# A change to a kernel

A Trainium2 kernel in Tile. Each change is traced through the code before it is run; then its result is given, and at the end why.

## The reference

~~~python
import numpy as np
def setup_inputs():
    return {
        "x": np.random.randn(8192, 8192).astype(np.float32),
    }
def reference(x: np.ndarray) -> np.ndarray:
    a, b = np.split(x, 2, axis=-1)
    return a * (1 / (1 + np.exp(-b)))
import numpy as _np_drawn
_drawn = setup_inputs
def setup_inputs():
    _np_drawn.random.seed(32211537)
    return _drawn()
~~~

## The kernel

This version passes the check below.

~~~python
from contextlib import ExitStack
import concourse.bass as bass
import concourse.tile as tile
from concourse import mybir
from concourse._compat import with_exitstack
def _tiles(ctx, tc, x, out):
    nc = tc.nc
    P = nc.NUM_PARTITIONS
    DEP = mybir.DependencyInfo(mybir.DependencyClass.Sync, mybir.DependencyReason.DATA)
    fp32 = mybir.dt.float32
    SIG = mybir.ActivationFunctionType.Sigmoid
    n_rows, n_cols = x.shape
    half = n_cols // 2
    R = 2
    SLOTS = 2
    n_tiles = n_rows // (P * R)
    x_g = x.rearrange("(g p h r) m -> g h p (r m)", p=P, h=2, r=R)
    out_g = out.rearrange("(g p h r) m -> g h p (r m)", p=P, h=2, r=R)
    pool = ctx.enter_context(tc.tile_pool(name="io", bufs=1))
    xs = [pool.tile([P, R * n_cols], fp32, name=f"x_sb{k}") for k in range(SLOTS)]
    os = [pool.tile([P, R * half], fp32, name=f"o_sb{k}") for k in range(SLOTS)]
    whole = [(0, 8)]
    rows = [(0, 4), (4, 8)]
    cut = half // 16 * 3
    few_and_most = [(0, 8, 0, cut), (0, 8, cut, half)]
    fourths = [(k, k + 2, k % 4 * half // 4, (k % 4 + 2) * half // 4) for k in range(0, 8, 2)]
    loads = [whole] * n_tiles
    works = [few_and_most] * n_tiles
    stores = [whole] * n_tiles
    behind = [0] * n_tiles
    loads[0] = stores[0] = rows
    works[0] = works[-1] = fourths
    stores[-1] = [(0, 4), (4, 6), (6, 8)]
    behind[-1] = 1
    def meet(a, b):
        return a[0] < b[1] and b[0] < a[1]
    traced = [[] for _ in range(SLOTS)]
    load_of, mul_of, store_of = {}, {}, {}
    def place(i, ins, *needs):
        kept = {n.ins.name for n in needs}
        for e in traced[i % SLOTS]:
            if e.ins.name not in kept:
                tc.declare_no_dep(ins.ins, e.ins, reason="follows from the waits that are kept")
        traced[i % SLOTS].append(ins)
        tc.keep_in_program_order(ins)
        return ins
    def load(i):
        for lo, hi in loads[i]:
            c = slice(lo * n_cols // 4, hi * n_cols // 4)
            free = [m for w, m in mul_of.get(i - SLOTS, []) if meet(w, (lo, hi))]
            ins = nc.sync.dma_start(out=xs[i % SLOTS][:, c], in_=x_g[i // 2, i % 2, :, c])
            load_of.setdefault(i, []).append(((lo, hi), place(i, ins, *free)))
    def store(i, lo, hi):
        c = slice(lo * half // 4, hi * half // 4)
        ins = nc.scalar.dma_start(out=out_g[i // 2, i % 2, :, c], in_=os[i % SLOTS][:, c])
        done = [m for w, m in mul_of[i] if meet(w, (lo, hi))]
        store_of.setdefault(i, []).append(((lo, hi), place(i, ins, *done)))
    def work(i, lo, hi, near, far):
        rows = xs[i % SLOTS].rearrange("p (r h m) -> p r h m", r=R, h=2)
        packed = os[i % SLOTS].rearrange("p (r m) -> p r m", r=R)
        r, c = slice(lo // 4, (hi + 3) // 4), slice(near, far)
        b = rows[:, r, 1, c]
        landed = [s for w, s in load_of[i] if meet(w, (lo, hi))]
        gone = [s for w, s in store_of.get(i - SLOTS, []) if meet(w, (lo, hi))]
        by_sigmoid = 0 < i < n_tiles - 1
        needs = [*landed, *(gone if by_sigmoid else ())]
        sig = place(i, nc.scalar.activation(out=b, in_=b, func=SIG), *needs)
        engine = nc.gpsimd if far == cut and i > 1 else nc.vector
        mul = engine.tensor_mul(out=packed[:, r, c], in0=rows[:, r, 0, c], in1=b)
        if by_sigmoid:
            for s in gone:
                tc.add_manual_dep(sig.ins, s.ins.name, DEP, reason="frees the output slot")
        place(i, mul, sig, *(() if by_sigmoid else gone))
        mul_of.setdefault(i, []).append(((lo, hi), mul))
    for i in range(SLOTS):
        load(i)
    for i in range(n_tiles):
        due = list(stores[i])
        for k, piece in enumerate(works[i]):
            work(i, *piece)
            ready = works[i][k - behind[i]][1] if k >= behind[i] else 0
            while len(stores[i]) > 1 and k < len(works[i]) - 1 and due[0][1] <= ready:
                store(i, *due.pop(0))
        if i + SLOTS < n_tiles:
            load(i + SLOTS)
        for lo, hi in due:
            store(i, lo, hi)
def _launch_early(nc):
    SP = mybir.EngineType.SP
    entry, body = (b.instructions for b in nc.main_func.blocks[:2])
    load = next(i for i in body if i.engine == SP and i.opcode == "DMACopy")
    assert not load.sync_info.on_wait
    body.remove(load)
    where = next(k for k, i in enumerate(entry) if i.engine == SP and i.opcode == "Drain")
    entry.insert(where, load)
def _close_on_sync(nc):
    SP, POOL = mybir.EngineType.SP, mybir.EngineType.Pool
    ACT = mybir.EngineType.Activation
    block = nc.main_func.blocks[2].instructions
    waits = block[0]
    assert waits.engine == SP and waits.opcode == "Drain" and len(waits.sync_info.on_wait) > 1
    pool = [i for i in block if i.engine == POOL]
    drain1, gather1, release1, reset, clear, drain2, gather2, release2 = pool
    assert reset.is_reset_sema and clear.opcode == "ISA"
    others = [i for i in block[1:] if i.engine != POOL]
    arrive = [i for i in others[: len(others) // 2] if i.opcode == "Drain"]
    assert len(arrive) == 4
    body = nc.main_func.blocks[1].instructions
    last = [i for i in body if i.engine == ACT and i.opcode == "DMACopy"][-1].sync_info.on_update[0].id
    final = [w for w in waits.sync_info.on_wait if w.id == last]
    assert len(final) == 1
    def event(engine, wait, update=()):
        return mybir.InstEventSemaphore(
            name=nc.get_next_instruction_name(),
            engine=engine,
            debug=waits.debug,
            sync_info=mybir.SyncInfo(on_wait=[wait], on_update=list(update)),
        )
    n = len(block)
    for lo, hi in ((reset.reset_range_start, last), (last + 1, reset.reset_range_stop)):
        if lo < hi:
            nc.gpsimd.sem_clear(range(lo, hi))
    clears = block[n:]
    assert clears and all(i.opcode == "ISA" for i in clears)
    back = mybir.SyncUpdate(
        sync_type="semaphore",
        id=last,
        ant_name=final[0].ant_name,
        update_mode="sem-sub-imm",
        update_value=final[0].wait_value,
        update_reg=None,
    )
    block[:] = [
        *arrive,
        drain1,
        gather1,
        *(event(POOL, w) for w in waits.sync_info.on_wait if w.id != last),
        reset,
        *clears,
        drain2,
        event(SP, final[0], [back]),
    ]
@with_exitstack
def kernel_body(
    ctx: ExitStack,
    tc: tile.TileContext,
    x: bass.AP,
    out: bass.AP,
):
    nc = tc.nc
    with ExitStack() as pools:
        _tiles(pools, tc, x, out)
    tc.close()
    tc.compile()
    _launch_early(nc)
    _close_on_sync(nc)
_INS = ['x']
_OUTS = [((8192, 4096), 'float32')]
def kernel(**inputs):
    import numpy as _np
    import concourse.bacc as _bacc
    import concourse.tile as _tile
    from concourse import mybir as _mybir
    from concourse.bass_utils import run_bass_kernel_spmd as _run
    nc = _bacc.Bacc("TRN2", target_bir_lowering=False, num_devices=1)
    arrays, args = {}, []
    for name in _INS:
        a = _np.ascontiguousarray(inputs[name])
        if a.dtype.kind in "iu":
            a = a.astype(_np.int64)
        arrays[f"in_{name}_dram"] = a
        args.append(nc.dram_tensor(f"in_{name}_dram", a.shape, _mybir.dt.from_np(a.dtype), kind="ExternalInput").ap())
    for i, (shape, dtype) in enumerate(_OUTS):
        dt = _mybir.dt.from_np(_np.dtype(dtype))
        args.append(nc.dram_tensor(f"out_{i}_dram", shape, dt, kind="ExternalOutput").ap())
    with _tile.TileContext(nc) as tc:
        kernel_body(tc, *args)
    r = _run(nc, [arrays], core_ids=[0])
    got = tuple(r.results[0][f"out_{i}_dram"] for i in range(len(_OUTS)))
    return got[0]
~~~

## The check

Each version is built for the chip and then run in the instruction-level simulator with its race detector on. The run must end, and the outputs must be finite and agree with the reference within bounds. A version can fail by a data race, a semaphore race, a deadlock, NaN or inf, wrong values, a read of memory that it has not written, or a refusal by the build. The simulator fills memory that was never written with NaN and refuses most reads of bytes that still belong to an earlier tile. Tile gives a tile its slot at its first write; tiles of one tag take their slots in the order in which the code first writes them, while other ready work may be reordered; a deadlock over slots is found when the kernel is built.

## Change 1, to the kernel above

~~~diff
--- before.py
+++ after.py
@@ -13,6 +13,7 @@
     half = n_cols // 2
     R = 2
     SLOTS = 2
+    EDGE = 128
     n_tiles = n_rows // (P * R)
     x_g = x.rearrange("(g p h r) m -> g h p (r m)", p=P, h=2, r=R)
     out_g = out.rearrange("(g p h r) m -> g h p (r m)", p=P, h=2, r=R)
@@ -45,8 +46,12 @@
         tc.keep_in_program_order(ins)
         return ins
     def load(i):
+        if i == 1:
+            for c in (slice(0, EDGE), slice(EDGE, 2 * EDGE)):
+                ins = nc.scalar.dma_start(out=xs[i][:, c], in_=x_g[i // 2, i % 2, :, c])
+                load_of.setdefault(i, []).append(((0, 8), place(i, ins)))
         for lo, hi in loads[i]:
-            c = slice(lo * n_cols // 4, hi * n_cols // 4)
+            c = slice(2 * EDGE if i == 1 else lo * n_cols // 4, hi * n_cols // 4)
             free = [m for w, m in mul_of.get(i - SLOTS, []) if meet(w, (lo, hi))]
             ins = nc.sync.dma_start(out=xs[i % SLOTS][:, c], in_=x_g[i // 2, i % 2, :, c])
             load_of.setdefault(i, []).append(((lo, hi), place(i, ins, *free)))
~~~

### Trace

1. The diff, hunk by hunk.
 - Hunk 1 adds `EDGE = 128`, a column count.
 - Hunk 2, first part: for `i == 1` only, two DMAs are issued from `nc.scalar` into `xs[1]`, columns 0:128 and 128:256, from `x_g[0, 1]`. Each is recorded in `load_of[1]` with window (0, 8) and passed to `place` without needs.
 - Hunk 2, second part: the SP load of tile 1 starts at column 256 instead of 0. No pool, tag, shape or PSUM changes.

2. Coverage and legality. `n_cols` is 8192, so `xs[1]` has 16384 fp32 columns. `loads[1]` is `whole`, giving 0:128, 128:256 and 256:16384: no gap and no overlap. Source and destination slices are both [128, w] with equal widths and dtype. A plain copy from ACT is an HWDGE DMA, as the stores already are. Each edge row is 512 bytes. Bytes and shapes close here.

3. Other trips of `load`. `load(0)` uses (0,4) and (4,8), giving columns 0:8192 and 8192:16384, unchanged. A middle trip, `load(3)`, takes the `else` arm: `lo * n_cols // 4` is 0, the whole tile, with `free` holding both muls of tile 1. The last, `load(31)`, is the same in slot 1. Only tile 1 differs.

4. Does the tail surgery still find its instructions? `_launch_early` takes the first SP `DMACopy`, which is still the first piece of `load(0)`, as the edges are on ACT and traced later. `_close_on_sync` takes the last ACT `DMACopy`, `[-1]`, still the last store of tile 31. The assertions therefore see the same kinds of instruction. The semaphore numbers assigned to the DMAs may shift; that assignment is not printed, but `last` is read from the instruction itself.

5. Who waits for the edge DMAs? In `work(1, 0, 8, 0, 768)`, `cut` is 4096 // 16 * 3 = 768, and `landed` holds all three loads. They go to `place(i, nc.scalar.activation(out=b, in_=b, func=SIG), *needs)`. What does `place` do with needs? Its body only says `if e.ins.name not in kept: tc.declare_no_dep(...)`. It retains an existing dependency and creates none. The code makes one explicitly elsewhere, with `tc.add_manual_dep(sig.ins, s.ins.name, DEP, ...)` for the output slot, because the sigmoid does not touch that buffer.

6. Does the sigmoid touch the edge columns? `b = rows[:, r, 1, c]` with `"p (r h m) -> p r h m"`: h = 1 in row 0 is columns 4096 + 0:768, in row 1 it is 12288 + 0:768. The edges are columns 0:256, h = 0 of row 0. There is no overlap, so access tracking has no read-after-write between edge DMA and sigmoid to retain. The sigmoid waits for the SP load, which covers both of its runs. The second piece's sigmoid, 768:4096 of h = 1, likewise misses the edges.

7. Who reads the edges? `tensor_mul(..., in0=rows[:, r, 0, c], in1=b)` of the first piece, on VectorE since `i > 1` is false, reads row 0 columns 0:768, so all of 0:256. That mul really depends on both edge DMAs. Its `place(i, mul, sig, *(() if by_sigmoid else gone))` has `by_sigmoid` true (0 < 1 < 31), so `kept` is the sigmoid alone. The loop declares no dependency against every other entry of `traced[1]`, both edge DMAs included. The stated reason, "follows from the waits that are kept", held when one SP load covered h = 0 and h = 1 together; for the edges it no longer holds.

8. Can something else order them? The edge DMAs precede the sigmoid on the ACT queue, but that is only issue order. The Trainium skill's DMA page says that data has landed only when the full completion increment has arrived, and that completion is not FIFO per issuing engine. The SP load's completion therefore says nothing about the edges either. The stores of tile 0 keep waits on muls of slot 0, not on the edges. No printed wait lies between the edge writes and the mul of tile 1.

9. Later accesses: `load(3)` rewrites columns 0:256 and keeps only the muls of tile 1 as needs, so its write-after-write against the edges is also unproven. It is met after step 7's pair.

10. Deadlock: nothing added waits on anything, since the edges have no needs and a fresh slot. Values: in simulated time the edges, 64 KiB each and issued early, may land long before the mul of tile 1, so stale data or NaN is unlikely to appear. The race detector judges order rather than arrival time.

11. Forecast: the edge DMA write of `xs[1]` columns 0:256 against the VectorE read by the first mul of tile 1 is unordered on every schedule, and ranks first. The `load(3)` overwrite follows. The reservation is that a tracker working on whole tiles would tie sigmoid to edges and close this; the code's use of slice-wise waits speaks against it. A data race is expected.

Verdict before the run: it fails with a data race (chance of passing: 8 in 100).

### Result

The version failed with a data race.

~~~text
RaceCondition: Single-core race (core 0)
READ(x_sb1_59) without proper synchronization with prior op WRITE(x_sb1_59) that updates DMAHW0_49 to 16, but this READ only waited on DMAHW0_49 >= 0. The prior op is SDMA packets on HWDGE queue of Activation (qActDynamicHW) engines 0,1,2,3,4,5,6,7,8,9,10,11,12,13,14,15 (#0 on engine 0).
Prior Instruction I-64 : ACT DMACopy out=[dt.float32@x_sb1_59_set:[[16384, 128], [1, 128]]] in=[dt.float32@in_x_dram_set+16384:[[32768, 128], [1, 128]]] queue=qActDynamicHW mode=Copy oob_is_err=True cce_op=AluOpType.bypass single_packet=False ant_dge_precooked=True  update:S[DMAHW0_49]+=16
Current Instruction I-79 : DVE TensorTensor wait:S[Activation_49]>=5 out=[dt.float32@o_sb1_61_set:[[8192, 128], [4096, 2], [1, 768]]] in=[dt.float32@x_sb1_59_set:[[16384, 128], [8192, 2], [1, 768]], dt.float32@x_sb1_59_set+4096:[[16384, 128], [8192, 2], [1, 768]]] op=AluOpType.mult  update:S[DVE_49]++1
~~~

## Trying a fix

Step 7 found this: I-64 is the first edge DMA, writing columns 0:128 of `xs[1]` and taking DMAHW0_49 to 16, and I-79 is the first mul of tile 1, waiting only for Activation_49>=5. That mul's `place` must keep both edges; `landed[:-1]` names them.

~~~diff
--- before.py
+++ after.py
@@ -76,5 +76,6 @@
             for s in gone:
                 tc.add_manual_dep(sig.ins, s.ins.name, DEP, reason="frees the output slot")
-        place(i, mul, sig, *(() if by_sigmoid else gone))
+        edges = landed[:-1] if i == 1 else []
+        place(i, mul, sig, *edges, *(() if by_sigmoid else gone))
         mul_of.setdefault(i, []).append(((lo, hi), mul))
     for i in range(SLOTS):
~~~

The first mul of tile 1 overlaps both edges, so its tracked dependencies survive and become waits. Its second piece misses them and gains none. `load(3)` waits for that mul, which closes the overwrite of step 9 through it. No edge waits on anything, so no cycle arises. The remaining risk is a later DMA sharing an edge's semaphore without being ordered behind the new wait; the semaphore assignment is not printed, but few DMAs precede that mul. Chance of passing: 88 in 100.

The patched version passed the check.

The run confirms that the kept waits order the mul behind the edges; the patched version was not run on a chip. It cures the fault with no order beyond what the mul needs, and gives up no part of the change. The cause's "must keep both edges" is too strong: `tc.add_manual_dep` from the sigmoid to both edges, as for the output slot, is another place to mend, untested.

## Why change 1 failed

`place` keeps tracked dependencies and creates none, so listing a DMA as a need of an instruction that does not touch its bytes does not by itself order the two. That rule comes from the code. Before the change, one SP load covered both halves, so the sigmoid's wait on it covered the multiply too. A chip is exposed: by the Trainium skill's DMA page, only the full completion increment shows landed data. A stale read on hardware was not observed.

The trace in hindsight. The forecast was right. Step 7 decided it, and step 6 supplied the other half by computing that the sigmoid misses columns 0:256.

The message settles step 11's reservation: the tracker did not tie the sigmoid to the edges, since the read waited at 0 on the DMA semaphore. It names the first edge; the second has the same fault by the code.

Step 9's overwrite by `load(3)` is, by the code, a further fault that the message does not report. The patched version orders it, since `load(3)` waits for both multiplies of tile 1, the first of which now waits for both edges.

To carry over. When a load is split in code that drops tracked dependencies by hand, check for each new piece which instruction really reads its bytes, and that this instruction keeps a wait on the piece or follows one that does. Naming a piece in the needs of an instruction that does not touch it keeps nothing by itself.
